# A change to a kernel

A Trainium2 kernel in raw Bass. Each change is traced through the code before it is run; then its result is given, and at the end why.

## The inputs

From the reference program:

~~~python
D_MODEL = 1024
BATCH = 1
SEQ = 256
DEPTH = 1
D_CONV = D_MODEL // 2
CONV_WIDTH = 31
M_INNER = D_MODEL // 2
M_HEADS = 4
M_HEAD_DIM = M_INNER // M_HEADS
QK_CONV_WIDTH = 4
CHUNK = 64
N_GROUPS = 4
E_PER_GROUP = 8
N_EXPERTS = N_GROUPS * E_PER_GROUP
TOP_K = 2
D_EXPERT = D_MODEL // 2
EXPERT_ROWS = 128
RMS_EPS = 1e-6
LN_EPS = 1e-5
IN_WIDTHS = (D_CONV, D_CONV, M_INNER, M_INNER, M_INNER, M_INNER, M_HEADS, M_HEADS, D_MODEL, D_MODEL)
D_IN = 2 * D_CONV + 4 * M_INNER + 2 * M_HEADS + 2 * D_MODEL
DEPTH_2 = 2
N_MIXERS = 2
GRID_W = 64
Q_BLOCK = 128
EPS = 1e-6
A_HEAD_DIM = 64
A_N_HEADS = D_MODEL // (2 * A_HEAD_DIM)
A_ROT = A_HEAD_DIM // 4
ROPE_THETA_1D = 500000.0
B_HEAD_DIM = 128
B_N_HEADS = D_MODEL // B_HEAD_DIM
B_N_KV = max(1, B_N_HEADS // 4)
B_GROUP = B_N_HEADS // B_N_KV
ROPE_THETA_AXIAL = 10000.0
D_FF = -(-8 * D_MODEL // (3 * 256)) * 256
N_A_LAYERS = (DEPTH_2 + 1) // 2
N_B_LAYERS = DEPTH_2 // 2
_drawn_inputs = setup_inputs
def setup_inputs(seed=0):
    out = dict(first_inputs(seed))
    for name, value in second_inputs(seed + 1).items():
        if name != "x":
            out[name + "_2"] = value
    return out
def setup_inputs(seed=0):
    import zlib
    import numpy as np
    out = dict(_drawn_inputs(seed))
    spreads = {}
    factors = {'b_ada': 2.771,
     'g_norm1': 8.0,
     'conv_dw_b': 7.345,
     'conv_ln_g': 8.0,
     'conv_ln_b': 8.0,
     'qk_conv_b': 8.0,
     'm_norm_g': 8.0,
     'g_norm2': 4.695,
     'b_rg': 8.0,
     'b_re': 8.0,
     'g_final': 2.686,
     'ada_b_2': 3.516,
     'norm1_g_2': 8.0,
     'norm2_g_2': 7.205,
     'a_lam_k1_2': 3.836,
     'a_lam_q2_2': 64.0,
     'a_lam_k2_2': 200.0,
     'a_subln_g_2': 8.0,
     'b_qnorm_g_2': 8.0,
     'b_knorm_g_2': 8.0,
     'final_g_2': 7.167}
    for name, (base, spread) in spreads.items():
        noise = np.random.default_rng([zlib.crc32(name.encode()), seed]).standard_normal(out[name].shape)
        drawn = base * np.exp(spread * noise) if base else spread * noise
        out[name] = __import__('jax').numpy.asarray(drawn.astype(out[name].dtype))
    for name, factor in factors.items():
        out[name] = (out[name] * factor).astype(out[name].dtype)
    return out
~~~

## The kernel

This version passes the check below. Parts that the changes do not touch are left out, as marked.

~~~python
from contextlib import ExitStack
import concourse.bass as bass
from concourse import mybir
F32 = mybir.dt.float32
I32 = mybir.dt.int32
ALU = mybir.AluOpType
ACT = mybir.ActivationFunctionType
AX = mybir.AxisListType
P = 128
S = 256
TT = S // P
D = 1024
KC = D // P
DC = D // 2
CC = DC // P
NH = 4
CONV_W = 31
QK_W = 4
NG, EPG = 4, 8
# ... lines 20 to 25 stand in the diff
RMS_EPS = 1e-6
LN_EPS = 1e-5
A_HEADS, A_HD, A_ROT = 8, 64, 16
B_HEADS, B_KV, B_HD = 8, 2, 128
D_FF = 2816
FJ = D_FF // (2 * P)
LAM_INIT = 0.2
NS = 6
SLOT = 4096
# ... lines 35 to 43 stand in the diff
        for _ in range(pairs[j]):
            plan[f"ada{m}"] = g
            m += 1
            g += 2
    for name, n in (("conv_out", 1), ("m_out", 1), ("w_out", 2), ("moe", 3 * NBLK), ("a_qkv", 6), ("a_o", 2),
                    ("ffn0", 2 * FJ), ("b_qkv", 3), ("b_o", 2), ("ffn1", 2 * FJ)):
        plan[name] = g
        g += n
    plan["end"] = g
    return plan, pairs
# ... lines 54 to 71 left out
def build(nc, a, out):
    plan, pairs_after = stream_plan()
# ... lines 74 to 80 left out
    mod_dram = nc.dram_tensor("mod_rows", [3, 6, D], F32, kind="Internal").ap()
    with ExitStack() as ctx:
        def sb(name, shape, dt=F32):
            return ctx.enter_context(nc.sbuf_tensor(name, shape, dt))
        def sem(name):
            return ctx.enter_context(nc.semaphore(name))
        bank = [ctx.enter_context(nc.psum_tensor(f"bank{i}", [P, 512], F32)) for i in range(8)]
        acc = bank[0:4]
        tpb = bank[4:6]
# ... lines 90 to 92 left out
        x = sb("x", [P, TT, D])
        h = sb("h", [P, TT, D])
        hT = sb("hT", [P, KC, S])
        mod = sb("mod", [P, 6, D])
        gvec = sb("gvec", [P, D])
        arow = sb("arow", [P, 2, D])
        part = sb("part", [P, 2, 512])
        ident = sb("ident", [P, P])
        ones = sb("ones", [P, P])
        sel = sb("sel", [P, 1])
        before = sb("before", [P, P])
        cap = sb("cap", [P, S])
        iota = sb("iota", [P, 2, R])
        iota4 = sb("iota4", [P, NG])
        iota32 = sb("iota32", [P, NE])
# ... lines 108 to 113 stand in the diff
        col = sb("col", [P, CC, 45])
        csb = sb("csb", [P, 16, 32])
        subcol = sb("subcol", [P, 1])
# ... lines 117 to 122 left out
        bifs = sb("bif", [P, 2])
        bif = bifs[HP:HP + NH, :]
# ... lines 125 to 127 left out
        def view(n, *dims):
            v = phase[:, top[0]:top[0] + n]
            top[0] += n
            assert top[0] <= PHASE, top[0]
            if len(dims) == 2:
                return v.rearrange("p (a b) -> p a b", b=dims[1])
            if len(dims) == 3:
                return v.rearrange("p (a b c) -> p a b c", b=dims[1], c=dims[2])
            if len(dims) == 4:
                return v.rearrange("p (a b c d) -> p a b c d", b=dims[1], c=dims[2], d=dims[3])
            return v
        UP, QP = S + CONV_W - 1, S + QK_W - 1
        upad = view(CC * UP, CC, UP)
        uacc = view(CC * S, CC, S)
        cacc = view(CC * S, CC, S)
        qpad = view(CC * QP, CC, QP)
        kpad = view(CC * QP, CC, QP)
        vm = view(TT * NH * (P + 1), TT, NH, P + 1)
        hm = view(TT * DC, TT, DC)
# ... lines 147 to 149 left out
        wif = view(KC * 8, KC, 8)
        rmcol = view(16, 2, TT, NH)
# ... lines 152 to 157 stand in the diff
        sgb = mod[:, 3:5, :]
        so = mod[:, 5, :].rearrange("p (t n) -> p t n", t=TT)
# ... lines 160 to 203 left out
        tmp = part
        wc = part[:, :, :].rearrange("p b (t n) -> p b t n", t=TT)
        full = [sem(f"ring_full{i}") for i in range(NS)]
        gate_full = [sem(f"gate_full{i}") for i in range(NS)]
# ... lines 208 to 217 stand in the diff
        sq_done, rstd_done, h_done, x_done = (sem(n) for n in ("sq_done", "rstd_done", "h_done", "x_done"))
        tp_full, tp_free = sem("tp_full"), sem("tp_free")
        g_full = sem("gemm_full")
        g_free = {"act": sem("gemm_free_act"), "dve": sem("gemm_free_dve")}
        gates_full, gates_done, gr_ready = sem("gates_full"), sem("gates_done"), sem("gate_rows_ready")
        gx_done = sem("gate_exp_done")
        qk_conv, qk_silu = sem("qk_conv"), sem("qk_silu")
        u_ready, ud_ready, usq_ready, ln_sqrt, un_ready, ut_ready = (
            sem(n) for n in ("u_ready", "u_centred", "u_squared", "ln_sqrt", "u_normed", "uT_ready"))
        st_full, st_free = sem("st_full"), sem("st_free")
        arg_ready, e_ready, pt_ready = sem("arg_ready"), sem("e_ready"), sem("pt_ready")
        hm_c, hm_sq, hm_var, hm_rstd, hm_ready = (sem(n) for n in ("hm_centred", "hm_squared", "hm_var", "hm_rstd", "hm_ready"))
        merged = sem("merged")
        g_exp, m_ready, routed = sem("route_exp"), sem("m_ready"), sem("routed")
        ovf_ready = sem("ovf_ready")
        gu_full, silu_done, hh_done, tr_full, tr_done, y_full, y_done = (
            sem(n) for n in ("gu_full", "silu_done", "hh_done", "tr_full", "tr_done", "y_full", "y_done"))
        pw_ready, ga_full, ga_done, moe_full = (sem(n) for n in ("pw_ready", "ga_full", "ga_done", "moe_full"))
        rope_done, lam_ready, lam_exp = sem("rope_done"), sem("lam_ready"), sem("lam_exp")
        s_full, mx_done, e_done, w_done = (sem(n) for n in ("s_full", "mx_done", "e_done", "w_done"))
        pv_full, pv_read = sem("pv_full"), sem("pv_read")
        o_done, o_sq, o_var, o_rstd, o_ready = (sem(n) for n in ("o_done", "o_sq", "o_var", "o_rstd", "o_ready"))
        f_full, fs_done, f_done, facc_full = (sem(n) for n in ("f_full", "fs_done", "f_done", "facc_full"))
        out_done = sem("out_done")
        def wait_item(pe, g, i=None, per=0):
            v = 16 * (g // NS + 1)
            if i is not None:
                assert per % NS == 0
                v = v + i * (16 * per // NS)
# ... lines 247 to 252 stand in the diff
                pe.wait_ge(g_free[who], emptied[k - 4])
        def used_before(name):
            end = len(gplan) if name is None else gindex[(name, 0)]
            return sum(who == "dve" for _, _, who in gplan[:end])
        def bank_of(name, j):
            return acc[gindex[(name, j)] % 4]
        def filled(eng, name, j):
            eng.wait_ge(g_full, gindex[(name, j)] + 1)
        def read(eng, name, j):
            k = gindex[(name, j)]
            eng.wait_ge(g_free[gplan[k][2]], emptied[k])
        def wait_x(eng, version, t=TT - 1):
            if version == 0:
                eng.wait_ge(x_in, 16)
            else:
                eng.wait_ge(x_done, TT * (version - 1) + t + 1)
        block = ctx.enter_context(nc.Block())
        @block.sync
        def _(sp):
            def load(dst, src, g, i=None, per=0, sems=full):
                if i is None:
                    if g >= NS:
                        sp.wait_ge(ring_used, g - NS + 1)
                else:
                    sp.wait_ge(ring_used, i * per + (g - NS + 1))
# ... lines 278 to 306 stand in the diff
                load(slot(g, KC, 512), kxn(a["w_in"][0])[:, :, c0:c0 + 512], g)
                for _ in range(2 * pairs_after[j]):
                    ada(n)
                    n += 1
            g = plan["conv_out"]
            load(slot(g, 4, D), kxn(a["w_conv_out"][0]), g)
            g = plan["m_out"]
            load(slot(g, 4, D), kxn(a["w_m_out"][0]), g)
            for j in range(2):
                g = plan["w_out"] + j
                load(slot(g, KC, 512), kxn(a["w_out"][0])[:, :, j * 512:(j + 1) * 512], g)
# ... lines 318 to 327 left out
            sp.wait_ge(ovf_ready, 1)
# ... lines 329 to 333 left out
            with sp.Else():
                for s_ in range(NS):
                    g = max(z for z in range(plan["moe"] + 3 * MAIN) if z % NS == s_)
                    sp.wait_ge(full[s_], 16 * (g // NS + 1))
                    sp.sem_inc(full[s_], 16 * (3 * SPILL // NS))
                sp.sem_inc(ring_used, 3 * SPILL)
# ... lines 340 to 345 left out
            def ffn(l):
                wi = a["f_w_in_2"][l].rearrange("(c p) (u n) -> p c u n", p=P, u=2)
                wo = a["f_w_out_2"][l].rearrange("(j m p) n -> j p m n", p=P, m=2)
                base = plan[f"ffn{l}"]
                def gu(j, g, i=None):
                    s = ring[:, g % NS, :].rearrange("p (c u n) -> p c u n", u=2, n=2 * P)
                    load(s[:, :, 0, :], wi[:, :, 0, bass.ds(j * (2 * P), 2 * P)], g, i, 6, gate_full)
                    sp.dma_start(s[:, :, 1, :], wi[:, :, 1, bass.ds(j * (2 * P), 2 * P)]).then_inc(full[g % NS], 16)
# ... lines 354 to 358 left out
                with sp.Fori(0, (FJ - 2) // 3) as i:
                    for s in range(3):
                        gu(i * 3 + (2 + s), base + 3 + 2 * s, i)
                        dn(i * 3 + (1 + s), base + 4 + 2 * s, i)
                dn(FJ - 1, base + 2 * FJ - 1)
            ffn(0)
            for j in range(3):
                g = plan["b_qkv"] + j
                load(slot(g, KC, 512), kxn(a["b_w_qkv_2"][0])[:, :, j * 512:(j + 1) * 512], g)
            for j in range(2):
                g = plan["b_o"] + j
                load(slot(g, KC, 512), kxn(a["b_w_o_2"][0])[:, :, j * 512:(j + 1) * 512], g)
            ffn(1)
        @block.gpsimd
        def _(pool):
            steps = [0]
            def step(ins):
                ins.then_inc(pool_step, 1)
                steps[0] += 1
# ... lines 378 to 387 stand in the diff
            step(pool.memset(upad[:, :, 0:CONV_W - 1], 0.0))
            step(pool.memset(qpad[:, :, 0:QK_W - 1], 0.0))
# ... lines 390 to 405 stand in the diff
                           allow_small_or_imprecise_dtypes=True))
            step(pool.iota(iota32[:, :], pattern=[[1, NE]], base=0, channel_multiplier=0,
                           allow_small_or_imprecise_dtypes=True))
            step(pool.iota(iotab[:, :, :], pattern=[[1, SPILL], [0, NE]], base=0, channel_multiplier=0,
# ... lines 410 to 427 stand in the diff
                     a["final_g_2"].rearrange("(o d) -> o d", o=1)]
            def load_gain(n):
                if n == 3:
                    wait_x(pool, 3)
                elif n >= 1:
                    pool.wait_ge(g_used, n if n <= 2 else n - 1)
                pool.dma_start(gvec[:, :], gains[n].broadcast_to([P, D])).then_inc(g_in, 16)
            def root(n_out, src, tmp_, width, eps, done):
                step(pool.tensor_scalar(tmp_, src, 1.0 / width, eps, ALU.mult, ALU.add))
                settle()
                n = tmp_.shape[-1]
                pool.tensor_tensor(n_out, tmp_, half[:, 0:1].to_broadcast([P, n]), ALU.pow).then_inc(done, 1)
# ... lines 440 to 456 stand in the diff
            pool.wait_ge(merged, 1)
            for v in range(3, 6):
                load_mod(0, v)
# ... lines 460 to 462 left out
            pool.dma_start(rbias[:, 0:NG], a["b_rg"].broadcast_to([P, NG])).then_inc(wr_in, 16)
            pool.dma_start(rbias[:, NG:36], a["b_re"].broadcast_to([P, NE])).then_inc(wr_in, 16)
            for v in range(3):
                load_mod(1, v)
            pool.wait_ge(h_done, 4)
            load_gain(2)
            for v in range(3, 5):
                load_mod(1, v)
# ... lines 471 to 476 left out
            def block_rows(q, i):
# ... lines 478 to 486 left out
                pool.tensor_tensor(pos4, pos4, rows64[:, 0:1].to_broadcast([P, 2 * TT]), ALU.subtract).then_inc(block_step, 1)
# ... lines 488 to 524 left out
            for v, name in enumerate(("a_lam_q1_2", "a_lam_k1_2", "a_lam_q2_2", "a_lam_k2_2")):
                pool.dma_start(lamv[:, v, :], a[name].broadcast_to([P, A_HD])).then_inc(att_in, 16)
# ... lines 527 to 544 left out
            pool.dma_start(qkg[:, 0, :], a["b_qnorm_g_2"].broadcast_to([P, P])).then_inc(att_in, 16)
            pool.dma_start(qkg[:, 1, :], a["b_knorm_g_2"].broadcast_to([P, P])).then_inc(att_in, 16)
# ... lines 547 to 558 left out
        def _(pe):
# ... lines 560 to 564 left out
            def fill(srcs, idn=P):
                k = n_tp[0]
                if k >= 2:
                    pe.wait_ge(tp_free, k - 1)
                for j, (src, c0) in enumerate(srcs):
                    rows_, cols_ = src.shape[0], src.shape[-1]
                    last = pe.transpose(tpb[k % 2][0:cols_, c0:c0 + rows_], src, ident[0:rows_, 0:rows_])
                last.then_inc(tp_full, 1)
                n_tp[0] += 1
            def turned():
                pe.wait_ge(tp_free, n_tp[0])
            def output(name, j):
                k = n_g[0]
                assert gplan[k][0:2] == (name, j), (gplan[k], name, j)
# ... lines 579 to 588 stand in the diff
                    g = plan[f"ada{m}"] + w
                    wait_item(pe, g)
                    if n == 0:
                        pe.wait_ge(csb_ready, 1)
                    if n >= 2:
                        pe.wait_ge(part_sb, n - 1)
                    s = slot(g, KC, 512)
                    v = 0 if m < 6 else 8
                    for k in (0, 2, 4, 6, 1, 3, 5, 7):
                        q = k // 2
                        last = pe.matmul(sc[w][32 * q:32 * q + 32, :], csb[:, v + k, :], s[:, k, :],
                                         start=(k % 2 == 0), stop=(k % 2 == 1))
                        if k == 0:
                            pay(last)
# ... lines 603 to 618 stand in the diff
                    for u in range(2):
                        fill([(h[:, t, (4 * u + c) * P:(4 * u + c + 1) * P], c * P) for c in range(4)])
                turned()
# ... lines 622 to 632 left out
            def by_tokens(name, j, t, lhs, rhs, kc):
                o = output(name, j)
                for k in range(kc):
                    last = pe.matmul(o[:, :], lhs[:, k, t * P:(t + 1) * P], rhs[:, k, :],
                                     start=(k == 0), stop=(k == kc - 1))
                    if k == 0:
# ... lines 639 to 650 stand in the diff
                for k in range(KC):
                    last = pe.matmul(tpb[0][HP:HP + NH, z * S:(z + 1) * S], wif[:, k, 4 * z:4 * z + 4], hT[:, k, :],
# ... lines 653 to 659 stand in the diff
                wait_item(pe, g)
                for u in range(2):
                    if j < 4:
# ... lines 663 to 668 left out
                for _ in range(pairs_after[j]):
                    if held:
                        combine(held.pop(0))
                    partial(m)
# ... lines 673 to 685 left out
            pe.wait_ge(gr_ready, 1)
            pe.wait_ge(row_done, 36)
# ... lines 688 to 695 left out
            def scores(hd):
                if hd == 0:
                    pe.wait_ge(qk_silu, 2 * CC)
# ... lines 699 to 721 left out
            pe.wait_ge(ut_ready, CC)
# ... lines 723 to 763 left out
            pe.matmul(o[:, 2 * NE:3 * NE], ones[:, :], mm_[:, 1, :], start=False, stop=True).then_inc(g_full, 1)
# ... lines 765 to 855 left out
            for z in range(2):
                pe.wait_ge(rope_done, z + 1)
                for t in range(TT):
                    for u in range(2):
                        src = (qsb, ksb)[z]
# ... lines 861 to 911 left out
            def swiglu(l):
                base = plan[f"ffn{l}"]
# ... lines 914 to 947 left out
                down_(0, base + 2, 0, True).then_inc(ring_used, 1)
                with pe.Fori(0, (FJ - 2) // 3) as i:
                    for s_ in range(3):
                        gate_up(2 + s_, base + 3 + 2 * s_, i * 3 + (2 + s_), i=i)
                        down_((1 + s_) % 3, base + 4 + 2 * s_, i * 3 + (1 + s_), False, i).then_inc(ring_used, 1)
                down_((FJ - 1) % 3, base + 2 * FJ - 1, FJ - 1, False, stop=True).then_inc(facc_full, 1)
# ... lines 954 to 992 left out
        def _(act):
            n_tp, steps = [0], [0]
            def empty(fn):
                k = n_tp[0]
                act.wait_ge(tp_full, k + 1)
                fn(tpb[k % 2]).then_inc(tp_free, 1)
                n_tp[0] += 1
            def chunks(bank_):
                return bank_[:, :].rearrange("p (c n) -> p c n", c=4)
            def to_feature_major(dst):
                for t in range(TT):
                    for u in range(2):
                        empty(lambda b: act.copy(dst[:, 4 * u:4 * u + 4, t * P:(t + 1) * P], chunks(b)))
            def squares(n):
                for t in range(TT):
                    wait_x(act, n, t)
                    act.activation(h[:, t, :], x[:, t, :], ACT.Square, accum_out=stat[:, n, t:t + 1]).then_inc(sq_done, 1)
            def take(name, j, dst, src, func=ACT.Copy, scale=1.0):
                filled(act, name, j)
                act.activation(dst, src(bank_of(name, j)), func, scale=scale).then_inc(g_free["act"], 1)
            two = lambda b: b[:, :].rearrange("p (c n) -> p c n", c=2)
            whole = lambda b: b[:, :]
            def vectors(b):
# ... lines 1016 to 1023 stand in the diff
            act.wait_ge(act_step, 1)
            act.activation(grow[:, 2, :], grow[:, 2, :], ACT.Ln, bias=1.0).then_inc(gx_done, 1)
            for j in range(2):
                take("glu_b", j, cacc[:, 2 * j:2 * j + 2, :], two, ACT.Sigmoid)
            for name, pad in (("q", qpad), ("k", kpad)):
                for j in range(2):
# ... lines 1030 to 1047 stand in the diff
            act.activation(cacc[:, :, :], uacc[:, :, :], ACT.Square).then_inc(usq_ready, 1)
            filled(act, "lnvar", 0)
            act.activation(ln[:, 1, :], bank_of("lnvar", 0)[:, 0:S], ACT.Sqrt, bias=eps5[:, 0:1], scale=1.0 / DC)\
# ... lines 1051 to 1056 left out
            for hd in range(NH):
# ... lines 1058 to 1060 left out
            for c in range(CC):
                act.activation(uT[:, c, :], uacc[:, c, :], ACT.Silu, bias=col[:, c, 33:34], scale=col[:, c, 32:33])\
                   .then_inc(ut_ready, 1)
            act.wait_ge(hm_c, 1)
            act.activation(cacc[:, :, :], hm[:, :, :].rearrange("p t (a n) -> p (t a) n", a=2), ACT.Square).then_inc(hm_sq, 1)
# ... lines 1066 to 1079 left out
            def gathered(half_, b, n):
                act.wait_ge(ga_full, n)
                act.copy(xg[:, b, 4 * half_:4 * half_ + 4, :], chunks(tpb[0])).then_inc(ga_done, 1)
            gathered(0, 0, 1)
            gathered(1, 0, 2)
            def four_blocks(i):
                for q in range(BODY):
                    act.wait_ge(gu_full, i * BODY + (q + 1))
                    act.activation(sg, sc[0][:, 0:256], ACT.Silu).then_inc(silu_done, 1)
# ... lines 1089 to 1107 left out
            def a_exp(hd):
                act.wait_ge(mx_done, hd + 1)
                for c in range(2):
                    for t in range(TT):
                        j = 2 * c + t
                        act.activation(ex[:, hd % 2, c, t, :], score_banks[hd % 2][c][:, t * S:(t + 1) * S], ACT.Exp,
                                       bias=nmx[:, hd % 2, j:j + 1], accum_out=ssum[:, hd % 2, j:j + 1]).then_inc(e_done, 1)
# ... lines 1115 to 1129 left out
            def swiglu(l):
                def silu(m, v):
                    act.wait_ge(f_full, v)
                    act.activation(fs[:, m, :], sc[m][:, 0:S], ACT.Silu).then_inc(fs_done, 1)
# ... lines 1134 to 1153 left out
            def b_exp(hd):
                act.wait_ge(mx_done, A_HEADS + hd + 1)
                for t in range(TT):
                    act.activation(ex[:, hd % 2, 0, t, :], sc[hd % 2][:, t * S:(t + 1) * S], ACT.Exp,
                                   bias=nmx[:, hd % 2, t:t + 1], scale=B_HD ** -0.5,
# ... lines 1159 to 1174 left out
        def _(dve):
            steps = [0]
            def step(ins):
                ins.then_inc(dve_step, 1)
                steps[0] += 1
                return steps[0]
            def settle(n=None):
                dve.wait_ge(dve_step, steps[0] if n is None else n)
            def bc(ap, shape):
                return ap.to_broadcast(shape)
            def parts(m):
                for w in range(2):
                    n = 2 * m + w
# ... lines 1188 to 1210 stand in the diff
                    settle(s[t])
                    dve.tensor_tensor(h[:, t, :], h[:, t, :], mod[:, sh, :], ALU.add).then_inc(h_done, 1)
# ... lines 1213 to 1220 stand in the diff
            dve.wait_ge(small_in, 48)
            li, lf, lt, ng, rr, mr = (grow[:, z, :] for z in range(6))
            step(dve.tensor_scalar(li, tpb[0][HP:HP + NH, 0:S], bif[:, 0:1], None, ALU.add))
# ... lines 1224 to 1245 stand in the diff
                    for c in range(CC):
                        w = col[:, c, col0 + stride * j:col0 + stride * j + 1]
                        src = pad[:, c, j:j + S]
                        if j == 0:
                            ins = dve.tensor_scalar(dst[:, c, :], src, w, col[:, c, bias_col:bias_col + 1], ALU.mult, ALU.add)
                        else:
                            settle(last_of[key, c])
                            ins = dve.scalar_tensor_tensor(dst[:, c, :], src, w, dst[:, c, :], ALU.mult, ALU.add)
# ... lines 1254 to 1257 left out
            def u_taps(j0, j1):
                taps(upad, uacc, j0, j1, CONV_W, 0, 1, 31, "u", u_ready)
            def q_conv(z):
                read(dve, ("q", "k")[z], 1)
                if z:
                    dve.wait_ge(qk_silu, CC)
                taps((qpad, kpad)[z], cacc, 0, QK_W, QK_W, 35 + z, 2, 43 + z, ("q", "k")[z], qk_conv)
            def glu():
                for j in range(2):
                    filled(dve, "glu_a", j)
                    read(dve, "glu_b", j)
                    two = bank_of("glu_a", j)[:, :].rearrange("p (c n) -> p c n", c=2)
                    dve.tensor_tensor(upad[:, 2 * j:2 * j + 2, CONV_W - 1:UP], two, cacc[:, 2 * j:2 * j + 2, :], ALU.mult)\
# ... lines 1271 to 1279 stand in the diff
                rows_(m)
            filled(dve, "lnsum", 0)
            dve.tensor_scalar(ln[:, 0, :], bank_of("lnsum", 0)[:, 0:S], 1.0 / DC, None, ALU.mult).then_inc(g_free["dve"], 1)
            read(dve, "lnsum", 0)
            dve.wait_ge(u_ready, CC)
            dve.tensor_tensor(uacc[:, :, :], uacc[:, :, :], bc(ln[:, 0:1, :], [P, CC, S]), ALU.subtract).then_inc(ud_ready, 1)
# ... lines 1286 to 1323 left out
            dve.tensor_tensor(uacc[:, :, :], uacc[:, :, :], bc(ln[:, 0:1, :], [P, CC, S]), ALU.mult).then_inc(un_ready, 1)
# ... lines 1325 to 1329 left out
            dve.tensor_tensor(hv, hv, bc(mst[:, 0:8].unsqueeze(2), [P, 8, P]), ALU.subtract).then_inc(hm_c, 1)
# ... lines 1331 to 1352 left out
            def residual(name, l):
                dve.wait_ge(mod_in[2], 16 * (l + 1))
# ... lines 1355 to 1364 left out
            def add_sums(l):
                dve.wait_ge(mod_in[5], 16 * (l + 1))
# ... lines 1367 to 1382 left out
            dve.tensor_tensor(lg, bank_of("route", 0)[:, 0:72].rearrange("p (t n) -> p t n", t=TT),
                              bc(rbias.unsqueeze(1), [P, TT, 36]), ALU.add).then_inc(g_free["dve"], 1)
# ... lines 1385 to 1390 left out
            dve.tensor_tensor(c(4, 4), gl, bc(c(16), [P, TT, NG]), ALU.subtract).then_inc(g_exp, 1)
# ... lines 1392 to 1415 left out
            dve.tensor_tensor(c(20), c(19), c(18), ALU.subtract).then_inc(g_exp, 1)
# ... lines 1417 to 1456 left out
            def four_blocks(i):
                for q in range(BODY):
# ... lines 1459 to 1461 left out
                    dve.tensor_copy(trs, tpb[1][:, :]).then_inc(tr_done, 1)
# ... lines 1463 to 1468 left out
            with dve.If(spilled > 0):
                with dve.Fori(MAIN // BODY, NBLK // BODY) as i:
                    four_blocks(i)
            dve.wait_ge(moe_full, 1)
            add_sums(0)
            dve.wait_ge(g_in, 16 * 3)
            dve.wait_ge(rstd_done, 3)
            for t in range(TT):
                dve.wait_ge(x_done, 2 * TT)
                dve.scalar_tensor_tensor(x[:, t, :], x[:, t, :], rstd[:, 2, t:t + 1], gvec[:, :], ALU.mult, ALU.mult)\
                   .then_inc(x_done, 1)
# ... lines 1480 to 1484 left out
            settle()
            dve.tensor_reduce(lam[:, 0:2], lamv[:, 0:3:2, :], AX.X, ALU.add).then_inc(lam_ready, 1)
            def rotate(x1, x2, cos, sin, t4, last=None):
# ... lines 1488 to 1491 left out
                settle()
# ... lines 1493 to 1547 left out
            dve.tensor_tensor(ov, ov, bc(hst[:, 32:48].unsqueeze(2), [P, 16, P]), ALU.mult).then_inc(o_ready, 1)
# ... lines 1549 to 1592 left out
            def b_take(hd):
                dve.wait_ge(pv_full, A_HEADS + hd + 1)
                dve.tensor_tensor(osb[:, :, hd * P:(hd + 1) * P],
                                  acc[hd % 2][:, 0:2 * P].rearrange("p (t n) -> p t n", t=TT),
                                  bc(rsum[:, hd % 2, 0:2].unsqueeze(2), [P, TT, P]), ALU.mult).then_inc(pv_read, 1)
# ... lines 1598 to 1605 left out
                if hd >= 1:
                    b_take(hd - 1)
            b_take(B_HEADS - 1)
            residual("bo", 2)
            norm(6, 2, 5, False)
            swiglu(1)
            dve.wait_ge(g_in, 16 * 8)
            dve.wait_ge(rstd_done, 8)
            for t in range(TT):
                dve.wait_ge(x_done, 7 * TT)
                dve.scalar_tensor_tensor(h[:, t, :], x[:, t, :], rstd[:, 7, t:t + 1], gvec[:, :], ALU.mult, ALU.mult)\
                   .then_inc(o_done, 1)
_INS = ["x", "c", "w_ada", "b_ada", "g_norm1", "w_in", "b_if", "conv_dw_w", "conv_dw_b", "conv_ln_g", "conv_ln_b",
        "w_conv_out", "qk_conv_w", "qk_conv_b", "m_norm_g", "w_m_out", "w_out", "g_norm2", "w_rg", "b_rg", "w_re",
        "b_re", "w_e_gate", "w_e_up", "w_e_down", "g_final", "c_2", "ada_w_2", "ada_b_2", "norm1_g_2", "norm2_g_2",
        "a_w_qkv_2", "a_w_o_2", "a_lam_q1_2", "a_lam_k1_2", "a_lam_q2_2", "a_lam_k2_2", "a_subln_g_2", "b_w_qkv_2",
# ... lines 1622 to 1648 left out
~~~

## The check

Each version is built for the chip and then run in the instruction-level simulator with its race detector on. The run must end, and the outputs must be finite and agree with the reference within bounds. A version can fail by a data race, a semaphore race, a deadlock, NaN or inf, wrong values, a read of memory that it has not written, or a refusal by the build. The simulator fills memory that was never written with NaN and refuses most reads of bytes that still belong to an earlier tile.

## Change 1, to the kernel above

~~~diff
--- before.py
+++ after.py
@@ -20,6 +20,7 @@
 NE = NG * EPG
 R = 64
 MAIN = NE
+FIRST = 2
 SPILL = 8
 NBLK = MAIN + SPILL
 BODY = 4
@@ -35,9 +36,10 @@
 PHASE = 10372
 BIG = 1e30
 def stream_plan():
-    pairs = [2, 2] + [1] * 8
-    plan = {f"ada{m}": 2 * m for m in range(6)}
-    m, g = 6, 12
+    pairs = [1, 1, 2, 2, 2, 2, 2, 2, 1, 1]
+    assert FIRST + sum(pairs) == 18
+    plan = {f"ada{m}": 2 * m for m in range(FIRST)}
+    m, g = FIRST, 2 * FIRST
     for j in range(10):
         plan[f"w_in{j}"] = g
         g += 1
@@ -108,6 +110,8 @@
         iotab = sb("iotab", [P, SPILL, NE])
         rows = hT[0:45, 0:2, :].rearrange("p a n -> p (a n)")
         rows2 = hT[0:17, 2, 0:P]
+        BP = 32
+        biases = arow[BP:BP + 18, 0, :]
         HP = 96
         grow = arow[HP:HP + NH, :, :].rearrange("p a n -> p (a n)")[:, 0:6 * S].rearrange("p (a n) -> p a n", n=S)
         headsel = arow[HP:HP + NH, 1, 2 * S:D].rearrange("p (a n) -> p a n", n=P)
@@ -152,6 +156,7 @@
         emcol = view(8, TT, NH)
         mst = view(64)
         ln = view(2 * S, 2, S)
+        selall = view(P)
         uT = phase[:, 0:CC * S].rearrange("p (a b) -> p a b", b=S)
         hmT = qpad[:, :, 0:S]
         sga = h
@@ -208,10 +213,10 @@
         ring_used = sem("ring_used")
         x_in, rows_in, small_in, wr_in, rope_in, att_in = (sem(n) for n in ("x_in", "rows_in", "small_in", "wr_in", "rope_in", "att_in"))
         g_in, g_used = sem("g_in"), sem("g_used")
-        bias_in = [sem(f"bias_in{i}") for i in range(2)]
+        rows2_in, bias0_in, bias_in = sem("rows2_in"), sem("bias0_in"), sem("bias_in")
         mod_out = sem("mod_out")
         mod_in = [sem(f"mod_in{v}") for v in range(6)]
-        consts = sem("consts")
+        ident_ready, consts = sem("ident_ready"), sem("consts")
         pool_step, block_step, dve_step, act_step = (sem(n) for n in ("pool_step", "block_step", "dve_step", "act_step"))
         cols_ready, csb_ready = sem("cols_ready"), sem("csb_ready")
         part_full, part_sb, row_full, row_done = (sem(n) for n in ("part_full", "part_sb", "row_full", "row_done"))
@@ -247,6 +252,9 @@
             pe.wait_ge(full[g % NS], v)
         def slot(g, c, n):
             return ring[:, g % NS, 0:c * n].rearrange("p (c n) -> p c n", n=n)
+        def mod_row(m):
+            q = 64 * (m // 2 % 2)
+            return arow[q:q + 1, m % 2, :]
         def wait_empty(pe, k):
             if k >= 4:
                 who = gplan[k - 4][2]
@@ -278,29 +286,35 @@
                 sp.dma_start(dst, src).then_inc(sems[g % NS], 16)
             def kxn(w):
                 return w.rearrange("(c p) n -> p c n", p=P)
-            sp.dma_start(rows2[0:8, :], a["c"].rearrange("o (c p) -> (o c) p", p=P)).then_inc(rows_in, 16)
-            sp.dma_start(rows2[8:16, :], a["c_2"].rearrange("o (c p) -> (o c) p", p=P)).then_inc(rows_in, 16)
-            sp.dma_start(rows2[16:17, :], a["a_subln_g_2"]).then_inc(rows_in, 16)
-            sp.dma_start(x[:, :, :], a["x"][0].rearrange("(t p) d -> p t d", p=P)).then_inc(x_in, 16)
+            sp.dma_start(rows2[0:8, :], a["c"].rearrange("o (c p) -> (o c) p", p=P)).then_inc(rows2_in, 16)
+            sp.dma_start(rows2[8:16, :], a["c_2"].rearrange("o (c p) -> (o c) p", p=P)).then_inc(rows2_in, 16)
+            sp.dma_start(rows2[16:17, :], a["a_subln_g_2"]).then_inc(rows2_in, 16)
             def ada(n):
                 w = a["w_ada"][0] if n < 12 else a["ada_w_2"][(n - 12) // 12]
                 g = plan[f"ada{n // 2}"] + n % 2
                 load(slot(g, KC, 512), kxn(w)[:, :, (n % 12) * 512:(n % 12 + 1) * 512], g)
-            for n in range(12):
-                ada(n)
-                if n == 0:
-                    sp.dma_start(rows[0:31, :], a["conv_dw_w"][0]).then_inc(rows_in, 16)
-                    sp.dma_start(rows[31:32, :], a["conv_dw_b"]).then_inc(rows_in, 16)
-                    sp.dma_start(rows[32:33, :], a["conv_ln_g"]).then_inc(rows_in, 16)
-                    sp.dma_start(rows[33:34, :], a["conv_ln_b"]).then_inc(rows_in, 16)
-                    sp.dma_start(rows[34:35, :], a["m_norm_g"]).then_inc(rows_in, 16)
-                    sp.dma_start(rows[35:43, :], a["qk_conv_w"][0].rearrange("t (h n) -> (t h) n", h=2)).then_inc(rows_in, 16)
-                    sp.dma_start(rows[43:45, :], a["qk_conv_b"][0].rearrange("(h n) -> h n", h=2)).then_inc(rows_in, 16)
-                    for z in range(2):
-                        sp.dma_start(bif[:, z:z + 1], a["b_if"][0, NH * z:NH * z + NH].rearrange("(h o) -> h o", o=1))\
-                          .then_inc(small_in, 16)
-                    sp.dma_start(wif, kxn(a["w_in"][0])[:, :, 6 * DC:6 * DC + 8]).then_inc(small_in, 16)
-            n = 12
+            ada(0)
+            sp.dma_start(x[:, :, :], a["x"][0].rearrange("(t p) d -> p t d", p=P)).then_inc(x_in, 16)
+            ada(1)
+            sp.dma_start(mod[:, 0:FIRST, :], a["b_ada"][0:1, 0:FIRST * D].rearrange("o (v d) -> o v d", v=FIRST)
+                         .broadcast_to([P, FIRST, D])).then_inc(bias0_in, 16)
+            sp.dma_start(gvec[:, :], a["g_norm1"].broadcast_to([P, D])).then_inc(g_in, 16)
+            ada(2)
+            sp.dma_start(rows[0:31, :], a["conv_dw_w"][0]).then_inc(rows_in, 16)
+            sp.dma_start(rows[31:32, :], a["conv_dw_b"]).then_inc(rows_in, 16)
+            sp.dma_start(rows[32:33, :], a["conv_ln_g"]).then_inc(rows_in, 16)
+            sp.dma_start(rows[33:34, :], a["conv_ln_b"]).then_inc(rows_in, 16)
+            sp.dma_start(rows[34:35, :], a["m_norm_g"]).then_inc(rows_in, 16)
+            sp.dma_start(rows[35:43, :], a["qk_conv_w"][0].rearrange("t (h n) -> (t h) n", h=2)).then_inc(rows_in, 16)
+            sp.dma_start(rows[43:45, :], a["qk_conv_b"][0].rearrange("(h n) -> h n", h=2)).then_inc(rows_in, 16)
+            ada(3)
+            for z in range(2):
+                sp.dma_start(bif[:, z:z + 1], a["b_if"][0, NH * z:NH * z + NH].rearrange("(h o) -> h o", o=1))\
+                  .then_inc(small_in, 16)
+            sp.dma_start(wif, kxn(a["w_in"][0])[:, :, 6 * DC:6 * DC + 8]).then_inc(small_in, 16)
+            sp.dma_start(biases[0:6, :], a["b_ada"].rearrange("l (v d) -> (l v) d", d=D)).then_inc(bias_in, 16)
+            sp.dma_start(biases[6:18, :], a["ada_b_2"].rearrange("l (v d) -> (l v) d", d=D)).then_inc(bias_in, 16)
+            n = 2 * FIRST
             for j in range(10):
                 g = plan[f"w_in{j}"]
                 c0 = j * 512 if j < 6 else j * 512 + 8
@@ -378,10 +392,19 @@
             def settle():
                 pool.wait_ge(pool_step, steps[0])
             step(pool.memset(ident[:, :], 0.0))
+            settle()
+            pool.affine_select(out=ident[:, :], in_=ident[:, :], compare_op=ALU.not_equal, fill=1.0, base=0,
+                               pattern=[[-1, P]], channel_multiplier=1).then_inc(ident_ready, 1)
+            step(pool.memset(selall[:, :], 0.0))
+            step(pool.memset(sel[:, :], 0.0))
+            for q in range(4):
+                settle()
+                step(pool.memset(selall[32 * q:32 * q + 1, :], 1.0))
+                step(pool.memset(sel[32 * q:32 * q + 1, :], 1.0))
+            settle()
             step(pool.memset(ones[:, :], 1.0))
             step(pool.memset(before[:, :], 1.0))
             step(pool.memset(cap[:, :], 0.0))
-            step(pool.memset(sel[:, :], 0.0))
             step(pool.memset(half[:, :], -0.5))
             step(pool.memset(eps5[:, :], LN_EPS))
             step(pool.memset(rows64[:, :], float(R)))
@@ -390,16 +413,10 @@
             step(pool.memset(kpad[:, :, 0:QK_W - 1], 0.0))
             step(pool.memset(vm[:, :, :, P:P + 1], 1.0))
             settle()
-            step(pool.affine_select(out=ident[:, :], in_=ident[:, :], compare_op=ALU.not_equal, fill=1.0, base=0,
-                                    pattern=[[-1, P]], channel_multiplier=1))
             step(pool.affine_select(out=before[:, :], in_=before[:, :], compare_op=ALU.is_gt, fill=0.0, base=0,
                                     pattern=[[1, P]], channel_multiplier=-1))
             step(pool.affine_select(out=cap[:, 0:P], in_=cap[:, 0:P], compare_op=ALU.is_ge, fill=-BIG, base=0,
                                     pattern=[[1, P]], channel_multiplier=-1))
-            for q in range(4):
-                settle()
-                step(pool.memset(sel[32 * q:32 * q + 1, :], 1.0))
-            settle()
             step(pool.iota(iota[:, :, :], pattern=[[0, 2], [1, R]], base=0, channel_multiplier=0,
                            allow_small_or_imprecise_dtypes=True))
             step(pool.iota(iota4[:, :], pattern=[[1, NG]], base=0, channel_multiplier=0,
@@ -410,18 +427,11 @@
                            allow_small_or_imprecise_dtypes=True))
             settle()
             pool.tensor_tensor(half[:, :], half[:, :], ones[:, 0:1], ALU.mult).then_inc(consts, 1)
-            def bias(m):
-                l, v = m // 6, m % 6
-                if m >= 2:
-                    pool.wait_ge(mod_out, 16 * (m - 1))
-                src = a["b_ada"][0:1] if l == 0 else a["ada_b_2"][l - 1:l]
-                pool.dma_start(arow[32 * l:32 * l + 1, m % 2, :], src[:, v * D:(v + 1) * D]).then_inc(bias_in[m % 2], 16)
             def store_row(m):
-                l, v = m // 6, m % 6
                 pool.wait_ge(row_done, 2 * (m + 1))
-                pool.dma_start(mod_dram[l, v:v + 1, :], arow[32 * l:32 * l + 1, m % 2, :]).then_inc(mod_out, 16)
+                pool.dma_start(mod_dram[m // 6, m % 6:m % 6 + 1, :], mod_row(m)).then_inc(mod_out, 16)
             def load_mod(l, v):
-                pool.wait_ge(mod_out, 16 * (6 * l + v + 1))
+                pool.wait_ge(mod_out, 16 * (6 * l + v + 1 - FIRST))
                 pool.dma_start(mod[:, v, :], mod_dram[l, v:v + 1, :].broadcast_to([P, D])).then_inc(mod_in[v], 16)
             gains = [a["g_norm1"], a["g_norm2"], a["g_final"].rearrange("(o d) -> o d", o=1), a["norm1_g_2"][0:1],
                      a["norm2_g_2"][0:1], a["norm1_g_2"][1:2], a["norm2_g_2"][1:2],
@@ -440,17 +450,11 @@
             def norm_root(n):
                 pool.wait_ge(sq_done, TT * (n + 1))
                 root(rstd[:, n, :], stat[:, n, :], stat2[:, n, :], D, RMS_EPS, rstd_done)
-            bias(0)
-            bias(1)
-            load_gain(0)
             norm_root(0)
-            for m in range(18):
+            for m in range(FIRST, 18):
                 store_row(m)
-                if m + 2 < 18:
-                    bias(m + 2)
-                if m < 3:
-                    load_mod(0, m)
-                if m == 3:
+                if m == 4:
+                    load_mod(0, 2)
                     load_gain(1)
             pool.wait_ge(hm_var, 1)
             root(mst[:, 24:32], mst[:, 8:16], mst[:, 16:24], P, LN_EPS, hm_rstd)
@@ -579,10 +583,9 @@
                 wait_empty(pe, k)
                 n_g[0] += 1
                 return acc[k % 4]
-            pe.wait_ge(consts, 1)
-            pe.wait_ge(rows_in, 16 * 10)
+            pe.wait_ge(ident_ready, 1)
+            pe.wait_ge(rows2_in, 16 * 3)
             fill([(rows2, 0)])
-            fill([(rows[:, c * P:(c + 1) * P], 45 * c) for c in range(CC)])
             def partial(m):
                 for w in range(2):
                     n = 2 * m + w
@@ -603,16 +606,23 @@
                     last.then_inc(part_full, 1)
                     owed[0] += 1
             def combine(m):
-                l = m // 6
-                if m == 6:
+                if m == FIRST:
                     pe.wait_ge(gates_done, 1)
+                    pe.wait_ge(bias_in, 16 * 2)
+                q = 64 * (m // 2 % 2)
                 for w in range(2):
                     n = 2 * m + w
                     pe.wait_ge(part_sb, n + 1)
                     if n >= 2:
                         pe.wait_ge(row_done, n - 1)
-                    pe.matmul(tpb[w][32 * l:32 * l + 1, :], sel[:, 0:1], part[:, w, :], start=True, stop=True)\
-                        .then_inc(row_full, 1)
+                    if m < FIRST:
+                        last = pe.matmul(tpb[w][:, :], selall[:, :], part[:, w, :], start=True, stop=True)
+                    else:
+                        o = tpb[w][q:q + 1, :]
+                        pe.matmul(o, sel[:, 0:1], part[:, w, :], start=True, stop=False)
+                        last = pe.matmul(o, ident[BP:BP + 18, BP + m:BP + m + 1], biases[:, w * 512:(w + 1) * 512],
+                                         start=False, stop=True)
+                    last.then_inc(row_full, 1)
             def norm_turn(k):
                 for t in range(TT):
                     pe.wait_ge(h_done, 2 * k + t + 1)
@@ -639,12 +649,14 @@
                         pay(last)
                 last.then_inc(g_full, 1)
             partial(0)
+            pe.wait_ge(rows_in, 16 * 7)
+            fill([(rows[:, c * P:(c + 1) * P], 45 * c) for c in range(CC)])
+            partial(1)
             turned()
-            for m in range(6):
+            pe.wait_ge(consts, 1)
+            for m in range(FIRST):
                 combine(m)
-                if m < 5:
-                    partial(m + 1)
-            pe.wait_ge(row_done, 12)
+            pe.wait_ge(row_done, 2 * FIRST)
             norm_turn(0)
             pe.wait_ge(small_in, 48)
             for z in range(2):
@@ -653,7 +665,7 @@
                                      start=(k == 0), stop=(k == KC - 1))
             last.then_inc(gates_full, 1)
             names = ["glu_a", "glu_b", "q", "k", "v", "o", "ga", "ga", "gb", "gb"]
-            m = 6
+            m = FIRST
             held = []
             for j, name in enumerate(names):
                 g = plan[f"w_in{j}"]
@@ -1016,8 +1028,8 @@
                 act.activation(csb[:, :, :], b[:, 0:16].unsqueeze(2).to_broadcast([P, 16, 32]), ACT.Silu).then_inc(csb_ready, 1)
                 return act.activation(subcol[:, :], b[:, 16:17], ACT.Copy, scale=1.0 - LAM_INIT)
             empty(vectors)
+            squares(0)
             empty(lambda b: act.copy(col[:, :, :], b[:, 0:CC * 45].rearrange("p (c n) -> p c n", c=CC)))
-            squares(0)
             to_feature_major(hT)
             act.wait_ge(gates_done, 2)
             act.activation(grow[:, 2, :], grow[:, 2, :], ACT.Exp).then_inc(act_step, 1)
@@ -1030,18 +1042,18 @@
                     if name == "q" and j == 0:
                         act.wait_ge(consts, 1)
                     take(name, j, pad[:, 2 * j:2 * j + 2, QK_W - 1:QP], two)
-            for t in range(TT):
-                take("v", t, vm[:, t, :, 0:P], chunks)
             for c in range(CC):
                 act.wait_ge(qk_conv, c + 1)
                 act.activation(qpad[:, c, 0:S], cacc[:, c, :], ACT.Silu).then_inc(qk_silu, 1)
             for t in range(TT):
+                take("v", t, vm[:, t, :, 0:P], chunks)
+            for c in range(CC):
+                act.wait_ge(qk_conv, CC + c + 1)
+                act.activation(kpad[:, c, 0:S], cacc[:, c, :], ACT.Silu).then_inc(qk_silu, 1)
+            for t in range(TT):
                 take("o", t, so[:, t, :], whole, ACT.Sigmoid)
             for j in range(4):
                 take("ga", j, sga[:, j % 2, (j // 2) * 512:(j // 2 + 1) * 512], whole, ACT.Sigmoid)
-            for c in range(CC):
-                act.wait_ge(qk_conv, CC + c + 1)
-                act.activation(kpad[:, c, 0:S], cacc[:, c, :], ACT.Silu).then_inc(qk_silu, 1)
             for j in range(4):
                 take("gb", j, sgb[:, j % 2, (j // 2) * 512:(j // 2 + 1) * 512], whole, ACT.Sigmoid)
             act.wait_ge(ud_ready, 1)
@@ -1188,23 +1200,35 @@
                     dve.wait_ge(part_full, n + 1)
                     dve.tensor_copy(part[:, w, :], sc[w][:, :]).then_inc(part_sb, 1)
             def rows_(m):
-                l = m // 6
-                dve.wait_ge(bias_in[m % 2], 16 * (m // 2 + 1))
+                if m == 0:
+                    dve.wait_ge(bias0_in, 16)
+                if m >= FIRST + 4:
+                    dve.wait_ge(mod_out, 16 * (m - 3 - FIRST))
+                q = 64 * (m // 2 % 2)
                 for w in range(2):
                     n = 2 * m + w
                     dve.wait_ge(row_full, n + 1)
-                    o = arow[32 * l:32 * l + 1, m % 2, w * 512:(w + 1) * 512]
-                    dve.tensor_tensor(o, tpb[w][32 * l:32 * l + 1, :], o, ALU.add).then_inc(row_done, 1)
+                    if m < FIRST:
+                        o = mod[:, m, w * 512:(w + 1) * 512]
+                        dve.tensor_tensor(o, tpb[w][:, :], o, ALU.add).then_inc(row_done, 1)
+                    else:
+                        dve.tensor_copy(mod_row(m)[:, w * 512:(w + 1) * 512], tpb[w][q:q + 1, :]).then_inc(row_done, 1)
+            def wait_mod(l, v):
+                n = l + (v >= FIRST)
+                if n:
+                    dve.wait_ge(mod_in[v], 16 * n)
+                else:
+                    dve.wait_ge(row_done, 2 * (v + 1))
             def gain(n, l, v):
                 dve.wait_ge(g_in, 16 * (n + 1))
-                dve.wait_ge(mod_in[v], 16 * (l + 1))
+                wait_mod(l, v)
                 dve.scalar_tensor_tensor(mod[:, v, :], mod[:, v, :], 1.0, gvec[:, :], ALU.add, ALU.mult).then_inc(g_used, 1)
             def norm(n, l, k, first):
                 sh, scl = (0, 1) if first else (3, 4)
                 gain(n, l, scl)
                 dve.wait_ge(g_used, k + 1)
                 dve.wait_ge(rstd_done, n + 1)
-                dve.wait_ge(mod_in[sh], 16 * (l + 1))
+                wait_mod(l, sh)
                 s = [step(dve.scalar_tensor_tensor(h[:, t, :], x[:, t, :], rstd[:, n, t:t + 1], mod[:, scl, :],
                                                    ALU.mult, ALU.mult)) for t in range(TT)]
                 for t in range(TT):
@@ -1213,8 +1237,9 @@
             dve.wait_ge(consts, 1)
             dve.tensor_copy(headsel[:, :, :], bc(ident[HP:HP + NH, HP:HP + NH].unsqueeze(2), [NH, NH, P])).then_inc(dve_step, 1)
             steps[0] += 1
-            for m in range(6):
+            for m in range(FIRST):
                 parts(m)
+            for m in range(FIRST):
                 rows_(m)
             norm(0, 0, 0, True)
             dve.wait_ge(gates_full, 1)
@@ -1224,22 +1249,19 @@
             dve.tensor_scalar(lf, tpb[0][HP:HP + NH, S:2 * S], bif[:, 1:2], None, ALU.add).then_inc(gates_done, 1)
             dve.wait_ge(gates_done, 1)
             dve.scalar_tensor_tensor(lt, lf, -1.0, lf, ALU.mult, ALU.min).then_inc(gates_done, 1)
-            parts(6)
-            rows_(6)
-            parts(7)
-            rows_(7)
-            dve.wait_ge(gx_done, 1)
-            step(dve.scalar_tensor_tensor(lf, lf, 0.0, lt, ALU.min, ALU.subtract))
-            settle()
-            one = bc(ones[HP:HP + NH, 0:1], [NH, S])
-            step(dve.tensor_tensor_scan(mr, one, lf, 0.0, ALU.mult, ALU.add))
-            settle()
-            step(dve.tensor_tensor(rr, li, mr, ALU.subtract))
-            settle()
-            step(dve.tensor_tensor_scan(lt, rr, rr, 0.0, ALU.max, ALU.max))
-            settle()
-            step(dve.tensor_scalar(ng, lt, -1.0, None, ALU.mult))
-            dve.tensor_tensor(mr, mr, lt, ALU.add).then_inc(gr_ready, 1)
+            def gate_scans():
+                dve.wait_ge(gx_done, 1)
+                step(dve.scalar_tensor_tensor(lf, lf, 0.0, lt, ALU.min, ALU.subtract))
+                settle()
+                one = bc(ones[HP:HP + NH, 0:1], [NH, S])
+                step(dve.tensor_tensor_scan(mr, one, lf, 0.0, ALU.mult, ALU.add))
+                settle()
+                step(dve.tensor_tensor(rr, li, mr, ALU.subtract))
+                settle()
+                step(dve.tensor_tensor_scan(lt, rr, rr, 0.0, ALU.max, ALU.max))
+                settle()
+                step(dve.tensor_scalar(ng, lt, -1.0, None, ALU.mult))
+                dve.tensor_tensor(mr, mr, lt, ALU.add).then_inc(gr_ready, 1)
             last_of = {}
             def taps(pad, dst, j0, j1, width, col0, stride, bias_col, key, done=None):
                 for j in range(j0, j1):
@@ -1271,9 +1293,9 @@
                        .then_inc(g_free["dve"], 1)
                 read(dve, "glu_a", 1)
             dve.wait_ge(tp_free, 2)
-            slices = {9: glu, 10: lambda: q_conv(0), 11: lambda: u_taps(0, 5), 12: lambda: q_conv(1)}
-            slices.update({13 + i: (lambda i=i: u_taps(5 + 5 * i, 10 + 5 * i if i < 4 else CONV_W)) for i in range(5)})
-            for m in range(8, 18):
+            slices = {2: gate_scans, 3: glu, 4: lambda: q_conv(0), 5: lambda: u_taps(0, 3), 6: lambda: q_conv(1)}
+            slices.update({7 + i: (lambda i=i: u_taps(3 + 3 * i, 6 + 3 * i if i < 9 else CONV_W)) for i in range(10)})
+            for m in range(FIRST, 18):
                 parts(m)
                 if m in slices:
                     slices[m]()
~~~

### Trace

1. Hunks in order.
 - Constants: `FIRST = 2`.
 - `stream_plan`: two ada pairs come first, then `pairs = [1, 1, 2, 2, 2, 2, 2, 2, 1, 1]`, ring indices from m=2, g=4.
 - Buffers: `biases = arow[32:50, 0, :]`, and `selall = view(P)` in the phase buffer.
 - Semaphores: `rows2_in`, `bias0_in`, a single `bias_in`, `ident_ready`.
 - `mod_row(m)`: partition 0 or 64 of `arow`, half m % 2.
 - sync: load order; `mod[:, 0:2, :]` receives the bias, `gvec` the first gain.
 - gpsimd: constants reordered; `bias(m)` removed with its `mod_out` waits; stores run from m=2; `load_mod` counts drop by FIRST.
 - PE: `combine` has two forms; `partial(1)` moves ahead of `combine(0)`.
 - ACT: `squares(0)`, `v` and the silus reordered.
 - DVE: `rows_`, `wait_mod`; `parts(0)`, `parts(1)` run before `rows_(0)`; `gate_scans` and the tap slices move.

2. Stream counts. 2 + (1+1+2·6+1+1) = 2 + 16 = 18, which the new assert states. The ada loads total 36 and `w_in` 10, as before (12 + 24 + 10), so every `plan` entry from `conv_out` on keeps its index modulo 6. This closes.

3. Phase space. The printed views plus `selall` sum to 1144+1024+1024+1036+1036+1032+1024+64+16+8+64+512+128 = 8112 words of 10372. Lines 147 to 149 are left out and may hold more views, so the total cannot be formed.

4. Constants. `ident` is cleared, settled, then `affine_select` increments `ident_ready`; PE waits `ident_ready` before the first `fill`. `selall` gets 1.0 on partitions 0, 32, 64, 96, with a settle before each; `consts` follows a later settle, and PE has `pe.wait_ge(consts, 1)` before `combine(0)`. Who writes `selall` before its first read is answered there.

5. The wide `combine`. For m < 2 the matmul takes `selall[:, :]` (128×128) and `part[:, w, :]` (128×512) into `tpb[w][:, :]`, 512 fp32, exactly one bank. Every output partition receives the sum of `part` rows 0, 32, 64, 96, so `mod[:, m, :]` gets a broadcast row, added to a bias guarded by `bias0_in` ≥ 16. The form is right if `part` still holds row m.

6. Does `part` still hold row 0 when `combine(0)` reads it? `part = sb("part", [P, 2, 512])` has one slot per w and none per m. The new PE order is:
 - `partial(0)`: n=0 and 1, `part_full` reaches 2.
 - `pe.wait_ge(rows_in, 16 * 7)`, `fill`.
 - `partial(1)`: n=2 has `pe.wait_ge(part_sb, n - 1)`, that is part_sb ≥ 1; n=3 has part_sb ≥ 2. `part_full` reaches 4.
 - `turned()`, `consts`, then `combine(0)`: n=0 waits part_sb ≥ 1 and reads `part[:, 0, :]`; n=1 waits part_sb ≥ 2 and reads `part[:, 1, :]`.

 The new DVE order is:
 - `parts(0)`: writes `part[:, 0, :]` and `part[:, 1, :]`, part_sb 1, 2.
 - `parts(1)`: n=2 has `dve.wait_ge(part_full, n + 1)`, that is part_full ≥ 3, then `dve.tensor_copy(part[:, w, :], sc[w][:, :])` writes `part[:, 0, :]` again; n=3 writes `part[:, 1, :]` at part_full ≥ 4.
 - only then `rows_(0)` with `row_full` ≥ 1.

7. Is there an edge between the read in `combine(0)` and the write in `parts(1)`? The body of `parts` is the `part_full` wait and the copy, nothing else. `part_full` 3 comes from `partial(1)`, which PE now issues before `combine(0)`, so it says nothing about that read. In the other direction, `combine(0)` asks only for part_sb ≥ 1, not 3, so the read is not ordered after the overwrite either. `turned()` concerns `tp_free` alone, and `consts` is raised by gpsimd. No printed line orders the two accesses, in either direction.

8. How the old code held this: its loop ran `combine(m)` and then `partial(m + 1)`, so part_full for m+1 came after `combine(m)` on the PE queue, where the Trainium skill states that matmuls start and complete in program order. DVE likewise ran `parts(m)`, `rows_(m)` alternately. Both halves of that interlock are gone for m = 0, 1.

9. What happens on the machine. After the last matmul of `partial(1)` w=0, DVE may copy into `part[:, 0, :]` while PE runs w=1 and then reaches `combine(0)`. For w=0 the overwrite may well land first, in which case `mod[:, 0, :]`, the first shift row, is built from the partial sums of row 1. For w=1 the copy of n=3 becomes ready just as PE moves on to `combine(0)`, with no edge between them. The engines run unsynchronized, so the pair is a write against a read of the same SBUF bytes. No deadlock hides it: part_full reaches 4 without `combine`, and part_sb 1 and 2 are already up.

10. Could `combine(1)` be affected? It waits part_sb ≥ 3 and 4, which `parts(1)` gives; `row_done` ≥ 1 and 2 come from `rows_(0)`. `partial(2)` follows `combine(1)` on PE, so `parts(2)` is ordered. In the loop, `combine(held.pop(0))` precedes `partial(m)`, so the one-slot rule holds from there on.

11. `mod_out`. Without `bias`, stores 2 to 5 can all be in flight from gpsimd while `load_mod(0, 2)` waits 16, and `rows_(6)` waits 16·(6−3−2) = 16. The Trainium skill warns that two DMAs sharing one semaphore can fill each other's count. Nothing printed makes store 2 land before increments of store 3 arrive, so this is a second, later fault: it stands after row 4 at the earliest, well past `combine(0)`.

12. `mod_row` reuse: m=2, 3 use partition 64, m=4, 5 partition 0, m=6 partition 64 again, a distance of four that matches `rows_` from m=6. `biases` on 32 to 49 and `grow` on 96 to 99 are disjoint from both rows. The bias matmul takes partitions 32 to 49 for both operands and selects row m through `ident[32 + k, 32 + m]`. Its contents are right once `bias_in` ≥ 32, which `combine(FIRST)` asks.

13. `wait_mod`: l=0, v=0, 1 use `row_done` 2 and 4; l=1, v=0 needs 16 and v=3 needs 32, which fit one fewer load for v < 2. `gvec` is rewritten only after `g_used` ≥ 1. These close.

14. Weighing. The `part` overwrite is met first, in the opening of the kernel, and lacks an edge on every schedule. The wrong shift row is its consequence where the overwrite wins; the `mod_out` sharing comes later. The forecast is a data race on `part` between DVE's `parts(1)` copy and PE's `combine(0)` read.

Verdict before the run: it fails with a data race (chance of passing: 3 in 100).

### Result

The version failed with a data race.

~~~text
RaceCondition: Single-core race (core 0)
READ(part) without proper synchronization with prior op WRITE(part) which is DVE instruction #4, but this READ is only synchronized with DVE instructions through #3.
Prior Instruction I-4582 : DVE TensorCopy wait:S[part_full]>=3 out=[dt.float32@part_set:[[1024, 128], [1, 512]]] in=[dt.float32@bank6_set:[[512, 128], [1, 512]]]  update:S[part_sb]++1
Current Instruction I-1139 :  PE Matmult wait:S[part_sb]>=1 out=[dt.float32@bank4_set:[[512, 128], [1, 512]]] in=[dt.float32@part_set:[[1024, 128], [1, 512]], dt.float32@phase_set+10036:[[10372, 128], [1, 128]]] start_tensor_calc=True stop_tensor_calc=True tile_size=(128, 128) tile_position=(0, 0)  update:S[row_full]++1
~~~

## Trying a fix

Steps 6 and 7 found it: I-4582 with `part_full` >= 3 is `parts(1)`, w=0; I-1139 with `part_sb` >= 1 is `combine(0)`. A `row_full` wait must precede each reuse of `part`. Step 11's lost store interlock on `mod_out` is mended too.

~~~diff
--- before.py
+++ after.py
@@ -430,4 +430,6 @@
             def store_row(m):
                 pool.wait_ge(row_done, 2 * (m + 1))
+                if m > FIRST:
+                    pool.wait_ge(mod_out, 16 * (m - FIRST))
                 pool.dma_start(mod_dram[m // 6, m % 6:m % 6 + 1, :], mod_row(m)).then_inc(mod_out, 16)
             def load_mod(l, v):
@@ -1198,4 +1200,6 @@
                 for w in range(2):
                     n = 2 * m + w
+                    if n >= 2:
+                        dve.wait_ge(row_full, n - 1)
                     dve.wait_ge(part_full, n + 1)
                     dve.tensor_copy(part[:, w, :], sc[w][:, :]).then_inc(part_sb, 1)
~~~

`row_full` >= n - 1 counts the matmul that read the same half of `part`. It needs only the previous pair's copies, so `combine(0)` can run after `partial(1)` without a cycle. Each store now follows the completion of the earlier ones, which makes partial `mod_out` counts exact. The remaining risk is in the reordered ACT and DVE work, the left-out PE lines and later users of the phase buffer. Chance of passing: 82 in 100.

The patched version stopped with an error in the simulator.

~~~text
RuntimeError: Attempt to update semaphore #119 g_in in software dma but it must start at 0 and instead its value is 16
~~~

### A second try, on top of the first

The first fault is gone and another one that it hid now shows: `load_gain(1)` runs after `store_row(4)`, which needs `row_done` >= 10, far past `combine(0)`. The message says that a software DMA must find `g_in` at 0 and finds 16. The change moved the `g_norm1` load to `sp.dma_start`, a hardware-queue DMA that adds the first 16. The Pool queue's first software DMA on `g_in` is then `load_gain(1)`. A repair can keep one kind of DMA on `g_in`. Calling `load_gain(0)` on the Pool queue does so and leaves every count, 16 * (n + 1), 48 and 128, unchanged; a separate semaphore would shift them all. Apart from the ada loads, the change's other moved or new input loads use `rows2_in`, `rows_in`, `x_in`, `small_in`, `bias0_in` and `bias_in`, whose printed increments all come from sync. `mod_out` and `mod_in` get theirs from Pool.

~~~diff
--- before.py
+++ after.py
@@ -299,5 +299,4 @@
             sp.dma_start(mod[:, 0:FIRST, :], a["b_ada"][0:1, 0:FIRST * D].rearrange("o (v d) -> o v d", v=FIRST)
                          .broadcast_to([P, FIRST, D])).then_inc(bias0_in, 16)
-            sp.dma_start(gvec[:, :], a["g_norm1"].broadcast_to([P, D])).then_inc(g_in, 16)
             ada(2)
             sp.dma_start(rows[0:31, :], a["conv_dw_w"][0]).then_inc(rows_in, 16)
@@ -453,4 +452,5 @@
                 pool.wait_ge(sq_done, TT * (n + 1))
                 root(rstd[:, n, :], stat[:, n, :], stat2[:, n, :], D, RMS_EPS, rstd_done)
+            load_gain(0)
             norm_root(0)
             for m in range(FIRST, 18):
~~~

`g_in` is 0 at `load_gain(0)`, and the Pool queue alone raises it afterwards. That load waits for nothing; `gain(0, 0, 1)` still waits for 16 and `load_gain(1)` for `g_used` >= 1, so `gvec` stays ordered and no cycle arises. The two waits of the first try remain. What may still fail is a later consequence of the reordering that the run has not yet reached, in lines left out or in reuse of the phase buffer. Chance of passing: 83 in 100.

The patched version passed the check.

The runs confirm that the `part` race is gone with `partial(1)` still ahead of `combine(0)`, and that `load_gain(0)` on the Pool queue clears the `g_in` error; no chip ran the patched version. This cures both. The store wait was never tested alone; it gives up overlap between stores, and `gvec`'s load leaves sync. "It needs only the previous pair's copies" is false: `combine(0)` also follows `turned()` and `consts`, neither needing `parts(1)`. "A `row_full` wait must precede each reuse of `part`" asks too much: only `parts(1)` lacked the edge. From m = 2 on, the PE queue again runs the previous `combine` before `partial(m)`, as step 10 says, so `part_full` already covers that read.

## Why change 1 failed

The deciding rule for `part` is in the code: one buffer, and no edge between its reader and its next writer. Before the change, PE ran `combine(m)` ahead of `partial(m + 1)`, and DVE alternated `parts(m)` with `rows_(m)`.

The second rule comes from the simulator: a semaphore must be 0 at the first software DMA that raises it. The Trainium skill asks for a dedicated DMA semaphore that is 0 at its first DMA use. In the failing version `g_in` was 0 when sync first used it, but 16 at Pool's first software DMA. Before the change Pool issued the first gain load too.

A chip would be harmed by the first fault: engines synchronize only by semaphores, so row 0 could be built from row 1's sums (not run).

The trace in hindsight. Steps 6 and 7 decided the first fault.

Step 11 is false in "stores 2 to 5 can all be in flight from gpsimd while `load_mod(0, 2)` waits 16". That load is issued at `m == 4`, before `store_row(5)`, so only stores 2, 3 and 4 can be in flight then.

The shared count it blames is still a hazard in the failing version: the increments of stores 3 and 4 are ordered neither after the wait nor after the increments that it counts. No run showed it. The patched version lacks it, since `store_row(m)` waits `mod_out` ≥ 16 * (m - FIRST) before it issues the next store.

Step 13 closed the reuse of `gvec` by `g_used`, which holds, but did not ask which queue raises `g_in` first. That was the second fault, and the first run's race hid it.

Step 3's total was left open by missing lines. The message places `selall` at 10036, so it ends at 10036 + 128 = 10164, inside 10372.

To carry over. When a producer step is hoisted ahead of the previous consumer to overlap work, count the slots of the buffer between them and name the wait that holds the next write until the last read. A full-count raised by the hoisted producer no longer vouches for that read. When a DMA moves to another queue, check also which queue first raises its semaphore, and from what value.
